# A change to a kernel

A Trainium2 kernel in Tile. Each change is traced through the code before it is run; then its result is given, and at the end why.

## The reference

~~~python
import jax, jax.numpy as jnp
from jax import lax
import numpy as np
D_MODEL = 1024
BATCH = 1
SEQ = 2048
DEPTH = 1
N_META = 16
ATT_HEAD_DIM = 128
ATT_HEADS = D_MODEL // ATT_HEAD_DIM
ATT_WIDTH = ATT_HEADS * ATT_HEAD_DIM
LRU_WIDTH = D_MODEL
LRU_BLOCK_DIM = 64
LRU_BLOCKS = LRU_WIDTH // LRU_BLOCK_DIM
MIX_WIDTH = ATT_WIDTH + LRU_WIDTH
IN_WIDTH = 4 * ATT_WIDTH + 2 * LRU_WIDTH
CONV_WIDTH = 4
LRU_C = 8.0
Q_BLOCK = 128
RMS_EPS = 1e-6
kernel_name = "hymba_stickbreak_rglru_hybrid"
def rmsnorm(x, g):
    xf = x.astype(jnp.float32)
    y = xf * lax.rsqrt(jnp.mean(xf * xf, axis=-1, keepdims=True) + RMS_EPS)
    return (y * g.astype(jnp.float32)).astype(x.dtype)
def stick_breaking_attention(q, k, v):
    B, T, _ = q.shape
    pad = Q_BLOCK - N_META
    Tp = T + pad
    nb = Tp // Q_BLOCK
    scale = 1.0 / np.sqrt(ATT_HEAD_DIM).astype(np.float32)
    def to_heads(t):
        t = jnp.pad(t.astype(jnp.float32), ((0, 0), (pad, 0), (0, 0)))
        return t.reshape(B, Tp, ATT_HEADS, ATT_HEAD_DIM).transpose(0, 2, 1, 3)
    qh, kh, vh = to_heads(q), to_heads(k), to_heads(v)
    q_blocks = qh.reshape(B, ATT_HEADS, nb, Q_BLOCK, ATT_HEAD_DIM).transpose(2, 0, 1, 3, 4)
    kpos = jnp.arange(Tp)
    def one_block(args):
        i, qi = args
        qpos = i * Q_BLOCK + jnp.arange(Q_BLOCK)
        mask = (kpos[None, :] < qpos[:, None]) & (kpos[None, :] >= pad)
        z = jnp.einsum('bhqd,bhkd->bhqk', qi, kh) * scale
        log_beta = jax.nn.log_sigmoid(z)
        log_1m = jnp.where(mask, log_beta - z, 0.0)
        suffix = lax.cumsum(log_1m, axis=3, reverse=True) - log_1m
        w = jnp.where(mask, jnp.exp(log_beta + suffix), 0.0)
        return jnp.einsum('bhqk,bhkd->bhqd', w, vh)
    o = lax.map(one_block, (jnp.arange(nb), q_blocks))
    o = o.transpose(1, 0, 3, 2, 4).reshape(B, Tp, ATT_WIDTH)[:, pad:]
    return o.astype(q.dtype)
def rglru_branch(x, conv_w, conv_b, gate_a_w, gate_a_b, gate_x_w, gate_x_b, lru_lambda):
    B, T, _ = x.shape
    xp = jnp.pad(x, ((0, 0), (CONV_WIDTH - 1, 0), (0, 0)))
    xc = conv_b + sum(xp[:, j:j + T] * conv_w[j] for j in range(CONV_WIDTH))
    xb = xc.reshape(B, T, LRU_BLOCKS, LRU_BLOCK_DIM)
    r = jax.nn.sigmoid(jnp.einsum('btni,nij->btnj', xb, gate_a_w).reshape(B, T, LRU_WIDTH) + gate_a_b)
    i = jax.nn.sigmoid(jnp.einsum('btni,nij->btnj', xb, gate_x_w).reshape(B, T, LRU_WIDTH) + gate_x_b)
    log_a = (LRU_C * r.astype(jnp.float32)) * jax.nn.log_sigmoid(lru_lambda.astype(jnp.float32))
    a = jnp.exp(log_a)
    b = jnp.sqrt(-jnp.expm1(2.0 * log_a)) * (i * xc).astype(jnp.float32)
    def combine(left, right):
        a1, b1 = left
        a2, b2 = right
        return a1 * a2, a2 * b1 + b2
    _, h = lax.associative_scan(combine, (a, b), axis=1)
    return h.astype(x.dtype)
def hybrid_layer(h, pre_g, post_g, w_in, w_out, att_out_g, lru_out_g, conv_w, conv_b,
                 gate_a_w, gate_a_b, gate_x_w, gate_x_b, lru_lambda):
    u = rmsnorm(h, pre_g)
    p = u @ w_in
    A = ATT_WIDTH
    q, k, v, g_att, x_lru, g_lru = jnp.split(p, [A, 2 * A, 3 * A, 4 * A, 4 * A + LRU_WIDTH], axis=-1)
    att = rmsnorm(stick_breaking_attention(q, k, v), att_out_g) * jax.nn.silu(g_att)
    lru = rglru_branch(x_lru, conv_w, conv_b, gate_a_w, gate_a_b, gate_x_w, gate_x_b, lru_lambda)
    lru = rmsnorm(lru, lru_out_g) * jax.nn.silu(g_lru)
    y = jnp.concatenate([att, lru], axis=-1) @ w_out
    return h + rmsnorm(y, post_g)
def setup_inputs(seed: int = 0) -> dict:
    key = jax.random.key(seed)
    ks = jax.random.split(key, 16)
    f32 = jnp.float32
    x = jax.random.normal(ks[0], (BATCH, SEQ, D_MODEL), f32)
    meta_tokens = jax.random.normal(ks[1], (N_META, D_MODEL), f32)
    pre_g = 1.0 + 0.02 * jax.random.normal(ks[2], (DEPTH, D_MODEL), f32)
    post_g = 1.0 + 0.02 * jax.random.normal(ks[3], (DEPTH, D_MODEL), f32)
    w_in = jax.random.normal(ks[4], (DEPTH, D_MODEL, IN_WIDTH), f32) * D_MODEL ** -0.5
    w_out = jax.random.normal(ks[5], (DEPTH, MIX_WIDTH, D_MODEL), f32) * MIX_WIDTH ** -0.5
    att_out_g = 1.0 + 0.02 * jax.random.normal(ks[6], (DEPTH, ATT_WIDTH), f32)
    lru_out_g = 1.0 + 0.02 * jax.random.normal(ks[7], (DEPTH, LRU_WIDTH), f32)
    conv_w = jax.random.normal(ks[8], (DEPTH, CONV_WIDTH, LRU_WIDTH), f32) * CONV_WIDTH ** -0.5
    conv_b = 0.1 * jax.random.normal(ks[9], (DEPTH, LRU_WIDTH), f32)
    gate_a_w = jax.random.normal(ks[10], (DEPTH, LRU_BLOCKS, LRU_BLOCK_DIM, LRU_BLOCK_DIM), f32) * LRU_BLOCK_DIM ** -0.5
    gate_a_b = 0.1 * jax.random.normal(ks[11], (DEPTH, LRU_WIDTH), f32)
    gate_x_w = jax.random.normal(ks[12], (DEPTH, LRU_BLOCKS, LRU_BLOCK_DIM, LRU_BLOCK_DIM), f32) * LRU_BLOCK_DIM ** -0.5
    gate_x_b = 0.1 * jax.random.normal(ks[13], (DEPTH, LRU_WIDTH), f32)
    a_c = jax.random.uniform(ks[14], (DEPTH, LRU_WIDTH), f32, 0.9, 0.999)
    a0 = a_c ** (1.0 / LRU_C)
    lru_lambda = jnp.log(a0) - jnp.log1p(-a0)
    return {"x": x, "meta_tokens": meta_tokens, "pre_g": pre_g, "post_g": post_g,
            "w_in": w_in, "w_out": w_out, "att_out_g": att_out_g, "lru_out_g": lru_out_g,
            "conv_w": conv_w, "conv_b": conv_b, "gate_a_w": gate_a_w, "gate_a_b": gate_a_b,
            "gate_x_w": gate_x_w, "gate_x_b": gate_x_b, "lru_lambda": lru_lambda}
def reference(x, meta_tokens, pre_g, post_g, w_in, w_out, att_out_g, lru_out_g, conv_w, conv_b,
              gate_a_w, gate_a_b, gate_x_w, gate_x_b, lru_lambda):
    B = x.shape[0]
    meta = jnp.broadcast_to(meta_tokens.astype(x.dtype)[None], (B, N_META, D_MODEL))
    h = jnp.concatenate([meta, x], axis=1)
    for l in range(DEPTH):
        h = hybrid_layer(h, pre_g[l], post_g[l], w_in[l], w_out[l], att_out_g[l], lru_out_g[l],
                         conv_w[l], conv_b[l], gate_a_w[l], gate_a_b[l], gate_x_w[l], gate_x_b[l],
                         lru_lambda[l])
    return h[:, N_META:]
_drawn_inputs = setup_inputs
def setup_inputs(seed=0):
    import zlib
    import numpy as np
    out = dict(_drawn_inputs(seed))
    spreads = {}
    factors = {'pre_g': 2.768,
     'post_g': 4.242,
     'att_out_g': 5.473,
     'lru_out_g': 5.939,
     'gate_a_b': 5.026,
     'gate_x_b': 3.06}
    for name, (base, spread) in spreads.items():
        noise = np.random.default_rng([zlib.crc32(name.encode()), seed]).standard_normal(out[name].shape)
        drawn = base * np.exp(spread * noise) if base else spread * noise
        out[name] = __import__('jax').numpy.asarray(drawn.astype(out[name].dtype))
    for name, factor in factors.items():
        out[name] = (out[name] * factor).astype(out[name].dtype)
    return out
~~~

## The kernel

This version passes the check below. Parts that the changes do not touch are left out, as marked.

~~~python
# ... lines 1 to 3 stand in the diff
from concourse import mybir
from concourse.masks import make_identity
F32 = mybir.dt.float32
F32R = mybir.dt.float32r
F16 = mybir.dt.float16
AF = mybir.ActivationFunctionType
ALU = mybir.AluOpType
AX = mybir.AxisListType
PSUM = bass.MemoryType.PSUM
DRAM = bass.MemoryType.DRAM
BF16 = mybir.dt.bfloat16
P = 128
D = 1024
KT = D // P
NM = 16
S = 2048
T = NM + S
H = 8
NQ = S // P
# ... lines 23 to 27 left out
VSC = 2.0 ** -21
WS = 16384.0
NB = 1 + 2 * NQ
CW, CB, GAB, GXB, LAM, LRG, ATG = 0, 32, 40, 48, 56, 64, 72
NPP = 80
# ... lines 33 to 41 left out
def segments(n):
    cols = NM + P * n
    m = -(-cols // 1024)
    base, extra = divmod(n, m)
    sizes = [base] * m
    for j in range(extra):
        sizes[m - 1 - j] += 1
    out, b = [], 0
    for j, s in enumerate(sizes):
        out.append((b, s, j == 0))
        b += s
    return out[::-1]
def hybrid_layer(nc, tc, I, out):
    import contextlib
    act, dve, pool, pe, sp = nc.scalar, nc.vector, nc.gpsimd, nc.tensor, nc.sync
# ... lines 57 to 59 left out
    dram = es.enter_context(tc.tile_pool(name="scratch", bufs=1, space=DRAM))
    al_d = [dram.tile([KT, P, 512], F32, name=f"al_d{g}") for g in range(4)]
    aa_d = [dram.tile([KT, P, 512], F32, name=f"aa_d{g}") for g in range(4)]
    yl_d = dram.tile([S, D], F32, name="yl_d")
    const = es.enter_context(tc.tile_pool(name="const", bufs=1))
    pp = const.tile([P, NPP], F32, name="pp")
# ... lines 66 to 70 left out
    nsp = const.tile([P, KT], F32, name="nsp")
    nsp_m = const.tile([P, KT], F32, name="nsp_m")
    nsp_m2 = const.tile([P, KT], F32, name="nsp_m2")
    rl = const.tile([P, NQ], F32, name="rl")
    ra = const.tile([P, NQ], F32, name="ra")
    acc_l = const.tile([P, S], F32, name="acc_l")
    acc_a = const.tile([P, S], F32, name="acc_a")
    prm = lambda base, j: pp[:, base + j:base + j + 1]
    kp = es.enter_context(tc.tile_pool(name="kqv", bufs=1))
    sg = es.enter_context(tc.tile_pool(name="seg", bufs=2))
    op = es.enter_context(tc.tile_pool(name="o", bufs=2))
    sm = es.enter_context(tc.tile_pool(name="small", bufs=4))
    psz = es.enter_context(tc.tile_pool(name="psz", bufs=2, space=PSUM))
    pso = es.enter_context(tc.tile_pool(name="pso", bufs=1, space=PSUM))
    p1 = contextlib.ExitStack()
    up = p1.enter_context(tc.tile_pool(name="u", bufs=1))
    wp = p1.enter_context(tc.tile_pool(name="w", bufs=2))
    st = p1.enter_context(tc.tile_pool(name="stage", bufs=4))
    p2 = contextlib.ExitStack()
    rp = p2.enter_context(tc.tile_pool(name="rows", bufs=4, side="right"))
    sl = p2.enter_context(tc.tile_pool(name="lstage", bufs=1, side="right"))
    psm = p1.enter_context(tc.tile_pool(name="psm", bufs=2, space=PSUM))
# ... lines 93 to 95 left out
    def frow():
        return sg.tile([P, 1040], F32, name="row", bufs=5)
    def row():
        return rp.tile([P, 1036], F32, name="lrow")
    def stage(tag):
        return (st if tag == "sa" else sl).tile([P, 512], F32, name=tag, bufs=2)
    def load_w(col, home=None, raw=None):
        if raw is None:
            raw = wp.tile([P, KT, P], F32, name="wraw", bufs=1)
        else:
            raw = raw[:, :D].rearrange("p (k c) -> p k c", k=KT)
        if home is None:
            wH = wp.tile([P, KT, P], F16, name="wH", bufs=3)
            wL = wp.tile([P, KT, P], F16, name="wL", bufs=3)
        else:
            wH, wL = (home.bitcast(F16)[:, x * D:(x + 1) * D].rearrange("p (k c) -> p k c", k=KT) for x in range(2))
        sp.dma_start(out=raw, in_=I["w_in"][col])
        m = sm.tile([P, 4], F32, name="wm", bufs=6)
# ... lines 114 to 119 stand in the diff
        dve.tensor_scalar(out=m[:, 1:2], in0=m[:, 1:2], scalar1=1e-30, scalar2=2.0 ** -W_EXP, op0=ALU.max, op1=ALU.mult)
        dve.tensor_scalar(out=m[:, 1:2].bitcast(I32), in0=m[:, 1:2].bitcast(I32), scalar1=0x7F800000, scalar2=None,
                          op0=ALU.bitwise_and)
        dve.reciprocal(out=m[:, 3:4], in_=m[:, 1:2])
# ... lines 124 to 131 stand in the diff
        for kt in range(KT):
            for a, b in ((wH, uH), (wH, uL), (wL, uH)):
# ... lines 134 to 140 stand in the diff
        return t
    def norm_tile(src, rows, t0):
        xt = frow()
        x2 = sg.tile([P, 1024], F32, name="w") if t0 // P % 2 else sg.tile([P, 1024], F32, name="wT", bufs=3)
        sp.dma_start(out=xt[:rows, :D], in_=src)
        ss = sm.tile([P, 1], F32, name="ss")
        act.activation(out=x2[:rows, :D], in_=xt[:rows, :D], func=AF.Square, accum_out=ss[:rows])
        act.activation(out=ss[:rows], in_=ss[:rows], func=AF.Sqrt, bias=eps[:rows], scale=1.0 / D)
        dve.reciprocal(out=ss[:rows], in_=ss[:rows])
        pool.tensor_tensor(out=xt[:rows, :D], in0=xt[:rows, :D], in1=pgt[:rows], op=ALU.mult)
        xh, xl = x2.bitcast(F16)[:, :D], x2.bitcast(F16)[:, D:2 * D]
# ... lines 152 to 154 left out
        if t0 < PE_T:
# ... lines 156 to 159 left out
            act.copy(out=uH[:, :, t0:t0 + rows], in_=z[:, 0, :, :rows])
            dve.tensor_copy(out=uL[:, :, t0:t0 + rows], in_=z[:, 1, :, :rows])
            return
        sp.dma_start_transpose(uH[:, :, t0:t0 + rows], xh[:rows])
        sp.dma_start_transpose(uL[:, :, t0:t0 + rows], xl[:rows])
    KV_CH = [(0, 144), (144, 384), (528, 512), (1040, 512), (1552, 512)]
    kqv = {}
# ... lines 167 to 187 stand in the diff
            kqv["vl"] = sm.tile([P, len(KV_CH)], F32, name="vl", bufs=2)
            kqv["vu"] = unscale(w, 1.0 / VSC)
        v = kqv["v"]
        c0, n = KV_CH[j]
        a = kp.tile([P, 1040], F32, name="va")
        if j == 0:
# ... lines 194 to 200 stand in the diff
        t = stage("sv").bitcast(F16).rearrange("p (x c) -> p x c", x=2)
        act.copy(out=t[:, 0, :n], in_=d)
        dve.tensor_tensor(out=t[:, 1, :n], in0=d, in1=t[:, 0, :n], op=ALU.subtract)
        o = 0
        if j == 0:
            tm = sm.tile([P, P], F16, name="tm", bufs=1)
            pool.memset(tm[:, 3 * NM:], 0.0)
            for x, y in enumerate((0, 0, 1)):
                dve.tensor_copy(out=tm[:, x * NM:(x + 1) * NM], in_=t[:, y, 0:NM])
            sp.dma_start_transpose(v[:, 0:1, :], tm)
            o = NM
        b0, nb = (c0 + o - NM) // P, (n - o) // P
        dve.tensor_scalar(out=kqv["vb"][:, b0:b0 + nb].unsqueeze(2),
                          in0=a[:, 1 + o:1 + n].rearrange("p (b c) -> p b c", c=P)[:, :, P - 1:P],
                          scalar1=kqv["vu"], scalar2=None, op0=ALU.mult)
        for x in range(2):
            sp.dma_start_transpose(v[:, 1 + x * NQ + b0:1 + x * NQ + b0 + nb, :], t[:, x, o:n])
    def z_scale(wq, wk):
# ... lines 219 to 274 stand in the diff
        dve.scalar_tensor_tensor(out=g[:, :n], in0=ps[:, :n], scalar=w, in1=g[:, :n], op0=ALU.mult, op1=ALU.mult)
        return g
    def att_out(h, g, o, vsc):
        cs = slice(g * 512, (g + 1) * 512)
        ot = op.tile([P, 512], F32, name="ot")
        for i in range(4):
            c = slice(i * P, (i + 1) * P)
            act.activation(out=ot[:, c], in_=o[:, c], func=AF.Identity, scale=vsc,
                           bias=kqv["vb"][:, 4 * g + i:4 * g + i + 1])
        sq = op.tile([P, 512], F32, name="sq", bufs=1)
        act.activation(out=sq, in_=ot, func=AF.Square)
        if h == 0:
            pool.tensor_scalar(out=acc_a[:, cs], in0=sq, scalar1=1.0, scalar2=0.0, op0=ALU.mult, op1=ALU.add)
        else:
            pool.tensor_tensor(out=acc_a[:, cs], in0=acc_a[:, cs], in1=sq, op=ALU.add)
# ... lines 290 to 301 stand in the diff
    X_CH = split_chunks(HT, 3)
    def decay():
        lam = pp[:, LAM:LAM + KT]
        y = sm.tile([P, KT], F32, name="y", bufs=1)
        s2 = sm.tile([P, KT], F32, name="s2", bufs=1)
        pol = sm.tile([P, KT], F32, name="pol", bufs=1)
        dve.scalar_tensor_tensor(out=y, in0=lam, scalar=-1.0, in1=lam, op0=ALU.mult, op1=ALU.min)
        act.activation(out=y, in_=y, func=AF.Exp)
        dve.tensor_scalar(out=s2, in0=y, scalar1=2.0, scalar2=None, op0=ALU.add)
# ... lines 311 to 320 left out
        dve.scalar_tensor_tensor(out=nsp, in0=pol, scalar=2.0, in1=y, op0=ALU.mult, op1=ALU.add)
        dve.tensor_scalar(out=nsp, in0=nsp, scalar1=8.0, scalar2=None, op0=ALU.mult)
        dve.tensor_scalar(out=nsp_m, in0=nsp, scalar1=-1.0, scalar2=None, op0=ALU.mult)
        dve.tensor_scalar(out=nsp_m2, in0=nsp, scalar1=-2.0, scalar2=None, op0=ALU.mult)
    def lru_gates_w(c):
        raw = sl.tile([P, 2, P], F32, name="graw", bufs=1)
        gH = sl.tile([P, 2, P], F32R, name="gH", bufs=1)
        gL = sl.tile([P, 2, P], F32R, name="gL", bufs=1)
        sp.dma_start(out=raw, in_=I["gates"][c])
# ... lines 330 to 336 stand in the diff
            if half == 0:
                pool.memset(xs[0][:, 0:3], 0.0)
# ... lines 339 to 400 stand in the diff
                n = min(512 - a, HT - o)
                dve.scalar_tensor_tensor(out=gt[:, a:a + n], in0=hs[half][:, o:o + n], scalar=prm(LRG, c),
                                         in1=gt[:, a:a + n], op0=ALU.mult, op1=ALU.mult)
                a += n
            sp.dma_start(out=al_d[g][c], in_=gt)
    def inv_rms(acc, i0, n, dst, home, pt):
        for g in range(i0, i0 + n, 4):
            b3 = home().bitcast(BF16)
            a = acc[:, g * P:g * P + 512]
            for x in range(3):
                part = b3[:, x * 512:(x + 1) * 512]
                act.copy(out=part, in_=a)
                if x < 2:
                    dve.tensor_tensor(out=a, in0=a, in1=part, op=ALU.subtract)
            for i in range(4):
                for x in range(3):
                    pe.matmul(out=pt[:, g + i:g + i + 1], lhsT=b3[:, x * 512 + i * P:x * 512 + (i + 1) * P], rhs=onesb[:, 0:1],
                              start=(x == 0), stop=(x == 2))
        s = slice(i0, i0 + n)
        act.activation(out=dst[:, s], in_=pt[:, s], func=AF.Sqrt, bias=eps, scale=1.0 / D)
        dve.reciprocal(out=dst[:, s], in_=dst[:, s])
    sp.dma_start(out=pp, in_=I["pp"])
# ... lines 423 to 427 left out
    sp.dma_start(out=pgt, in_=I["pre_g"])
    dve.tensor_reduce(out=gm[:, 0:1], in_=pgt, axis=AX.X, op=ALU.max, apply_absolute_value=True)
    dve.tensor_scalar(out=gm[:, 0:1], in0=gm[:, 0:1], scalar1=1e-15, scalar2=2.0 ** -U_EXP, op0=ALU.max, op1=ALU.mult)
    dve.tensor_scalar(out=ius.bitcast(I32), in0=gm[:, 0:1].bitcast(I32), scalar1=0x7F800000, scalar2=None,
                      op0=ALU.bitwise_and)
    dve.reciprocal(out=gm[:, 3:4], in_=ius)
    pool.tensor_scalar(out=pgt, in0=pgt, scalar1=gm[:, 3:4], scalar2=0.0, op0=ALU.mult, op1=ALU.add)
# ... lines 435 to 449 stand in the diff
    norm_tile(I["meta"], NM, 0)
    done, xdone, xs = 0, 0, []
    for j, (c0, n) in enumerate(KV_CH):
        while NM + P * done < c0 + n:
            norm_tile(I["x"][done * P:(done + 1) * P, :], P, NM + P * done)
            if done < 3:
                prefetch(row() if done == 2 else None, None if done == 2 else row())
            done += 1
        if j == 4:
            gw = lru_gates_w(0)
            hs = lru_mix(0, xs[:1], gw)
        if j == 0:
            wk = take("k0")
        elif j == 1:
            wv, wq, wx = take("v0"), take("q0"), take("xl0")
# ... lines 465 to 476 left out
    def load_wo(half, homes, c0=0, c1=KT):
        ws = []
        for c in range(c0, c1):
            raw = lw["ar"].tile([P, D], F32, name="araw")
            wH, wL = homes(c)
            sp.dma_start(out=raw, in_=I["w_out"][half * D + c * P:half * D + (c + 1) * P, :])
            act.copy(out=wH, in_=raw)
            dve.tensor_tensor(out=wL, in0=raw, in1=wH, op=ALU.subtract)
            ws.append((wH, wL))
        return ws
    lw = {}
    def load_early():
        lw["ar"] = es.enter_context(tc.tile_pool(name="ar", bufs=3, side="right"))
# ... lines 490 to 567 stand in the diff
    psy = es.enter_context(tc.tile_pool(name="psy", bufs=3, space=PSUM))
    def home_wo(c):
        pool = lw["wo"] if c < 2 else wo
        return tuple(pool.tile([P, D], F32R, name=f"wo{x}{c}") for x in "HL")
    def home_att(c):
        if c == 0:
            return tuple(kp.tile([P, D], F32R, name=n) for n in ("kH", "kL"))
        if c == 1:
            return tuple(kp.tile([P, D], F32R, name=n) for n in ("qH", "qL"))
# ... lines 577 to 582 left out
            return tuple(sg.tile([P, D], F32R, name="wT", bufs=3) for _ in range(2))
        return home_wo((8, 9, 0)[c - 5])
    def out_proj(src, tt, ws):
        raw = lw["ar"].tile([P, KT, P], F32, name="araw")
# ... lines 587 to 589 left out
        sp.dma_start(out=raw, in_=src[g][:, :, o * P:(o + 1) * P].rearrange("c p t -> p c t"))
        act.copy(out=aH, in_=raw)
        dve.tensor_tensor(out=aL, in0=raw, in1=aH, op=ALU.subtract)
        for half in range(2):
            ps = psy.tile([P, 512], F32, name="y")
            cs = slice(512 * half, 512 * half + 512)
            k = 0
            for c in range(KT):
                wH, wL = ws[c]
# ... lines 599 to 606 left out
        gt = op.tile([P, 512], F32, name="ot")
        for i in range(12 if g == 2 else 12, 4 * g + 4):
            attend(i, zs, o)
        ot = att_out(H - 1, g, o, vsc)
        att_gate(H - 1, g, None, None, ot, gt)
    for tt in range(NQ):
        for half, cs, ps in out_proj(al_d, tt, ws):
# ... lines 614 to 618 left out
    sp.dma_start(out=pg[:, :D], in_=I["post_g"])
    for tt in range(NQ):
        rs = slice(tt * P, (tt + 1) * P)
# ... lines 622 to 624 left out
        sp.dma_start(out=yl[:, :D], in_=yl_d[rs, :])
        sp.dma_start(out=xt[:, :D], in_=I["x"][rs, :])
        ss = sm.tile([P, 2], F32, name="ss")
        for half, cs, ps in out_proj(aa_d, tt, ws):
# ... lines 629 to 635 left out
        for half in range(2):
# ... lines 637 to 645 left out
    pp = np.concatenate([cw] + [col(f[n][0]) for n in ("conv_b", "gate_a_b", "gate_x_b", "lru_lambda",
                                                       "lru_out_g", "att_out_g")], axis=1)
    ga, gx = (f[n][0].reshape(KT, 2, 64, 64) for n in ("gate_a_w", "gate_x_w"))
    g = np.stack([np.concatenate([ga[:, 0], gx[:, 0]], axis=2), np.concatenate([gx[:, 1], ga[:, 1]], axis=2)], axis=2)
    gates = np.concatenate([g, g], axis=1)
# ... lines 651 to 675 left out
~~~

## The check

Each version is built for the chip and then run in the instruction-level simulator with its race detector on. The run must end, and the outputs must be finite and agree with the reference within bounds. A version can fail by a data race, a semaphore race, a deadlock, NaN or inf, wrong values, a read of memory that it has not written, or a refusal by the build. The simulator fills memory that was never written with NaN and refuses most reads of bytes that still belong to an earlier tile. Tile gives a tile its slot at its first write; tiles of one tag take their slots in the order in which the code first writes them, while other ready work may be reordered; a deadlock over slots is found when the kernel is built.

## Change 1, to the kernel above

~~~diff
--- before.py
+++ after.py
@@ -1,3 +1,4 @@
+import heapq
 import numpy as np
 import concourse.bass as bass
 import concourse.tile as tile
@@ -114,6 +115,7 @@
         dve.tensor_reduce(out=m[:, 0:1], in_=raw, axis=AX.XY, op=ALU.max, apply_absolute_value=True)
         dg = sm.tile([P, P], BF16, name="dg", bufs=1)
         dve.tensor_scalar(out=dg, in0=identb, scalar1=m[:, 0:1], scalar2=None, op0=ALU.mult)
+        yield
         ps = psm.tile([P, 512], F32, name="mm")
         pe.matmul(out=ps[:, :P], lhsT=onesb, rhs=dg, start=True, stop=True)
         dve.tensor_reduce(out=m[:, 1:2], in_=ps[:, :P], axis=AX.X, op=ALU.max)
@@ -124,8 +126,12 @@
         dve.tensor_scalar(out=m[:, 2:3], in0=m[:, 1:2], scalar1=ius, scalar2=None, op0=ALU.mult)
         act.activation(out=wH, in_=raw, func=AF.Copy, scale=m[:, 3:4])
         dve.scalar_tensor_tensor(out=wL, in0=raw, scalar=m[:, 3:4], in1=wH, op0=ALU.mult, op1=ALU.subtract)
-        return wH, wL, m[:, 2:3]
+        yield wH, wL, m[:, 2:3]
     def proj(w, c0, n):
+        for ps in proj_steps(w, c0, n):
+            pass
+        return ps
+    def proj_steps(w, c0, n):
         wH, wL, _ = w
         ps = psm.tile([P, 512], F32, name="mm")
         k = 0
@@ -134,7 +140,7 @@
                 pe.matmul(out=ps[:, :n], lhsT=a[:, kt, :], rhs=b[:, kt, c0:c0 + n],
                           start=(k == 0), stop=(k == 3 * KT - 1))
                 k += 1
-        return ps
+            yield ps
     def unscale(w, f):
         t = sm.tile([P, 1], F32, name="us", bufs=6)
         dve.tensor_scalar(out=t, in0=w[2], scalar1=f, scalar2=None, op0=ALU.mult)
@@ -167,21 +173,21 @@
     def pair(ps, n, hi, lo):
         act.activation(out=hi, in_=ps[:, :n], func=AF.Copy, scale=PSC)
         dve.scalar_tensor_tensor(out=lo, in0=ps[:, :n], scalar=PSC, in1=hi, op0=ALU.mult, op1=ALU.subtract)
-    def k_chunk(h, w, j):
+    def k_chunk(h, w, j, ps=None):
         if j == 0:
             kqv["kH"] = kp.tile([P, T], F16, name="kH")
             kqv["kL"] = kp.tile([P, T], F16, name="kL")
         c0, n = KV_CH[j]
-        pair(proj(w, c0, n), n, kqv["kH"][:, c0:c0 + n], kqv["kL"][:, c0:c0 + n])
-    def q_chunk(h, w, j):
+        pair(ps or proj(w, c0, n), n, kqv["kH"][:, c0:c0 + n], kqv["kL"][:, c0:c0 + n])
+    def q_chunk(h, w, j, ps=None):
         if j == 0:
             kqv["qH"] = kp.tile([P, S], F16, name="qH")
             kqv["qL"] = kp.tile([P, S], F16, name="qL")
         c0, n = KV_CH[j]
         if j == 0:
             c0, n = NM, n - NM
-        pair(proj(w, c0, n), n, kqv["qH"][:, c0 - NM:c0 - NM + n], kqv["qL"][:, c0 - NM:c0 - NM + n])
-    def v_chunk(h, w, j):
+        pair(ps or proj(w, c0, n), n, kqv["qH"][:, c0 - NM:c0 - NM + n], kqv["qL"][:, c0 - NM:c0 - NM + n])
+    def v_chunk(h, w, j, ps=None):
         if j == 0:
             kqv["v"] = kp.tile([P, NB, P], F16, name="v")
             kqv["vb"] = sm.tile([P, NQ], F32, name="vb", bufs=2)
@@ -194,7 +200,7 @@
             pool.memset(a[:, 0:1], 0.0)
         else:
             dve.tensor_copy(out=a[:, 0:1], in_=kqv["vl"][:, j - 1:j])
-        act.activation(out=a[:, 1:n + 1], in_=proj(w, c0, n)[:, :n], func=AF.Copy, scale=VSC)
+        act.activation(out=a[:, 1:n + 1], in_=(ps or proj(w, c0, n))[:, :n], func=AF.Copy, scale=VSC)
         dve.tensor_copy(out=kqv["vl"][:, j:j + 1], in_=a[:, n:n + 1])
         d = a[:, 520:520 + n]
         pool.tensor_tensor(out=d, in0=a[:, 0:n], in1=a[:, 1:n + 1], op=ALU.subtract)
@@ -219,56 +225,68 @@
         t = sm.tile([P, 1], F32, name="zs", bufs=2)
         dve.tensor_scalar(out=t, in0=wq[2], scalar1=wk[2], scalar2=-SCALE / PSC ** 2, op0=ALU.mult, op1=ALU.mult)
         return t
-    def attend(i, zs, o):
-        kH, kL, qH, qL, v = (kqv[n] for n in ("kH", "kL", "qH", "qL", "v"))
-        qs = slice(i * P, i * P + P)
-        ocol = slice((i % 4) * P, (i % 4) * P + P)
-        segs = segments(i + 1)
-        prev = None
-        for si, (b0, nb, meta) in enumerate(segs):
-            s0 = 0 if meta else NM + P * b0
-            m0 = NM if meta else 0
-            L = P * nb + m0
-            parts = 1 if L <= 512 else 2
-            n = L // parts
-            z = psz.tile([P, 2, 512], F32, name="z")
-            for a in range(parts):
-                c = slice(s0 + a * n, s0 + (a + 1) * n)
+    class Seg:
+        def __init__(self, i, si, b0, nb, meta, n):
+            self.i, self.si, self.b0, self.nb, self.meta, self.last = i, si, b0, nb, meta, si == n - 1
+            self.m0 = NM if meta else 0
+            self.s0 = 0 if meta else NM + P * b0
+            self.L = P * nb + self.m0
+        def scores(self):
+            kH, kL, qH, qL = (kqv[n] for n in ("kH", "kL", "qH", "qL"))
+            qs = slice(self.i * P, self.i * P + P)
+            self.parts = 1 if self.L <= 512 else 2
+            n = self.n = self.L // self.parts
+            self.z = z = psz.tile([P, 2, 512], F32, name="z")
+            for a in range(self.parts):
+                c = slice(self.s0 + a * n, self.s0 + (a + 1) * n)
                 for x, (l, r) in enumerate(((qH, kH), (qH, kL), (qL, kH))):
                     pe.matmul(out=z[:, a, :n], lhsT=l[:, qs], rhs=r[:, c], start=(x == 0), stop=(x == 2))
-            om = frow()
-            act.activation(out=om[:, :L].rearrange("p (a c) -> p a c", a=parts), in_=z[:, :parts, :n], func=AF.Sigmoid,
-                           scale=zs)
-            if si == 0:
+        def products(self, zs, prev):
+            L, nb, m0, om = self.L, self.nb, self.m0, frow()
+            act.activation(out=om[:, :L].rearrange("p (a c) -> p a c", a=self.parts), in_=self.z[:, :self.parts, :self.n],
+                           func=AF.Sigmoid, scale=zs)
+            if self.si == 0:
                 pool.affine_select(out=om[:, L - P:L], in_=om[:, L - P:L], pattern=[[-1, P]],
                                    compare_op=ALU.is_gt, fill=1.0, base=0, channel_multiplier=1)
             dve.tensor_tensor_scan(out=om[:, 0:L][:, ::-1], data0=om[:, 0:L][:, ::-1], data1=om[:, 0:L][:, ::-1],
-                                   initial=WS if si == 0 else prev, op0=ALU.mult, op1=ALU.bypass)
-            prev = om[:, 0:1]
-            nt = 2 * nb + (1 if meta else 0)
+                                   initial=WS if self.si == 0 else prev, op0=ALU.mult, op1=ALU.bypass)
+            nt = 2 * nb + (1 if self.meta else 0)
             w = sg.tile([P, 16 * P], F16, name="w", bufs=2)
-            r0 = P if meta else 0
+            r0 = P if self.meta else 0
             hi, lo = w[:, r0:r0 + nb * P], w[:, r0 + nb * P:r0 + 2 * nb * P]
-            if meta:
+            if self.meta:
                 pool.memset(w[:, 3 * NM:P], 0.0)
                 mv = w[:, 0:4 * NM].rearrange("p (x c) -> p x c", c=2 * NM)
                 act.copy(out=mv[:, :, 0:NM], in_=om[:, 0:NM].unsqueeze(1).broadcast_to([P, 2, NM]))
                 dve.tensor_tensor(out=w[:, NM:2 * NM], in0=om[:, 0:NM], in1=w[:, 0:NM], op=ALU.subtract)
             act.copy(out=hi, in_=om[:, m0:L])
             dve.tensor_tensor(out=lo, in0=om[:, m0:L], in1=hi, op=ALU.subtract)
-            wT = sg.tile([P, 16, P], F16, name="wT", bufs=3)
-            sp.dma_start_transpose(wT[:, :nt, :], w[:, :nt * P])
+            self.wT = sg.tile([P, 16, P], F16, name="wT", bufs=3)
+            sp.dma_start_transpose(self.wT[:, :nt, :], w[:, :nt * P])
+            self.t0 = nt - 2 * nb
+            return om[:, 0:1]
+        def output(self, o):
+            v, wT, nb, b0 = kqv["v"], self.wT, self.nb, self.b0
             prods = []
-            if meta:
+            if self.meta:
                 prods.append((v[:, 0, :], wT[:, 0, :]))
-            t0 = nt - 2 * nb
             for b in range(nb):
                 vH, vL = v[:, 1 + b0 + b, :], v[:, 1 + NQ + b0 + b, :]
-                tH, tL = wT[:, t0 + b, :], wT[:, t0 + nb + b, :]
+                tH, tL = wT[:, self.t0 + b, :], wT[:, self.t0 + nb + b, :]
                 prods += [(vH, tH), (vH, tL), (vL, tH)]
+            c = slice((self.i % 4) * P, (self.i % 4) * P + P)
             for x, (l, r) in enumerate(prods):
-                pe.matmul(out=o[:, ocol], lhsT=l, rhs=r, start=(si == 0 and x == 0),
-                          stop=(si == len(segs) - 1 and x == len(prods) - 1))
+                pe.matmul(out=o[:, c], lhsT=l, rhs=r, start=(self.si == 0 and x == 0),
+                          stop=(self.last and x == len(prods) - 1))
+    def tile_segs(i):
+        segs = segments(i + 1)
+        return [Seg(i, si, *t, len(segs)) for si, t in enumerate(segs)]
+    def attend(i, zs, o):
+        prev = None
+        for sg_ in tile_segs(i):
+            sg_.scores()
+            prev = sg_.products(zs, prev)
+            sg_.output(o)
     def silu(ps, n, w, tag):
         g = stage(tag)
         act.activation(out=g[:, :n], in_=ps[:, :n], func=AF.Sigmoid, scale=w)
@@ -290,12 +308,12 @@
         return ot
     def att_gate_early(h, g, w, us):
         sp.dma_start(out=aa_d[g][h], in_=silu(proj(w, NM + 512 * g, 512), 512, us, "sa"))
-    def att_gate(h, g, w, us, ot, gt=None):
+    def att_gate(h, g, w, us, ot, gt=None, ps=None):
         if w is None:
             gt = gt or stage("sa")
             sp.dma_start(out=gt, in_=aa_d[g][h])
         else:
-            gt = silu(proj(w, NM + 512 * g, 512), 512, us, "sa")
+            gt = silu(ps or proj(w, NM + 512 * g, 512), 512, us, "sa")
         dve.scalar_tensor_tensor(out=gt, in0=ot, scalar=prm(ATG, h), in1=gt, op0=ALU.mult, op1=ALU.mult)
         sp.dma_start(out=aa_d[g][h], in_=gt)
     HT = T // 2
@@ -330,7 +348,7 @@
         act.copy(out=gH, in_=raw)
         dve.tensor_tensor(out=gL, in0=raw, in1=gH, op=ALU.subtract)
         return gH, gL
-    def lru_x(c, m, w, us, xs):
+    def lru_x(c, m, w, us, xs, ps=None):
         half, j = divmod(m, 3)
         if j == 0:
             xs.append(row())
@@ -339,62 +357,80 @@
             else:
                 dve.tensor_copy(out=xs[1][:, 0:3], in_=xs[0][:, HT:HT + 3])
         a, n = X_CH[j]
-        ps = proj(w, half * HT + a, n)
+        ps = ps or proj(w, half * HT + a, n)
         act.activation(out=xs[half][:, 3 + a:3 + a + n], in_=ps[:, :n], func=AF.Copy, scale=us)
-    def lru_mix(c, xs, gw, left=None):
-        xcs, rs, ss = [], [], []
-        for xl in xs:
-            xc = row()
+    class Mix:
+        def __init__(self, c, xs, gw, left=None):
+            self.c, self.xs, self.gw, self.left, self.xcs, self.rs, self.cs = c, xs, gw, left, [], [], {}
+        def conv(self, m):
+            c, xl, xc = self.c, self.xs[m], row()
+            self.xcs.append(xc)
             dve.tensor_scalar(out=xc[:, :HT], in0=xl[:, 0:HT], scalar1=prm(CW, 4 * c), scalar2=prm(CB, c),
                               op0=ALU.mult, op1=ALU.add)
             for j in range(1, 4):
                 dve.scalar_tensor_tensor(out=xc[:, :HT], in0=xl[:, j:j + HT], scalar=prm(CW, 4 * c + j),
                                          in1=xc[:, :HT], op0=ALU.mult, op1=ALU.add)
-            R = frow()
-            for a, n in X_CH:
-                gH, gL = gw
-                for blk in range(2):
-                    own, oth = (slice(0, 64), slice(64, P))[::1 - 2 * blk]
-                    cs = sl.tile([P, X_CH[0][1]], F32R, name=f"cs{blk}", bufs=1)
-                    act.copy(out=cs[own, :n], in_=xc[own, a:a + n])
-                    dve.tensor_tensor(out=cs[oth, :n], in0=xc[own, a:a + n], in1=cs[own, :n], op=ALU.subtract)
-                    ps = psm.tile([P, 512], F32, name="gg", bufs=1)
-                    pe.matmul(out=ps[:, :n], lhsT=gH[:, blk, :], rhs=cs[:, :n], start=True, stop=False)
-                    pe.matmul(out=ps[:, :n], lhsT=gL[:, blk, :], rhs=cs[:, :n], start=False, stop=True)
-                    act.activation(out=R[own, a:a + n], in_=ps[own, :n], func=AF.Sigmoid, bias=pp[own, GAB + c:GAB + c + 1])
-                    act.activation(out=xl[own, a:a + n], in_=ps[oth, :n], func=AF.Sigmoid, bias=pp[oth, GXB + c:GXB + c + 1])
-            pool.tensor_tensor(out=xc[:, :HT], in0=xc[:, :HT], in1=xl[:, :HT], op=ALU.mult)
-            xcs.append(xc)
-            rs.append(R)
-        for R in rs:
-            s = frow()
-            act.activation(out=s[:, :HT], in_=R[:, :HT], func=AF.Tanh, scale=nsp[:, c:c + 1])
-            ss.append(s)
-        for xl, R, s in zip(xs, rs, ss):
-            act.activation(out=xl[:, :HT], in_=R[:, :HT], func=AF.Exp, scale=nsp_m[:, c:c + 1])
-            act.activation(out=R[:, :HT], in_=R[:, :HT], func=AF.Exp, scale=nsp_m2[:, c:c + 1])
-            dve.scalar_tensor_tensor(out=s[:, :HT], in0=R[:, :HT], scalar=1.0, in1=s[:, :HT], op0=ALU.add, op1=ALU.mult)
-        for s in ss:
-            act.activation(out=s[:, :HT], in_=s[:, :HT], func=AF.Sqrt)
-        for a_t, xc, s in zip(xs, xcs, ss):
-            half = 0 if left is None else 1
-            pool.tensor_tensor(out=xc[:, :HT], in0=xc[:, :HT], in1=s[:, :HT], op=ALU.mult)
-            init = left[:, HT - 1:HT] if half else 0.0
-            left = xc
-            dve.tensor_tensor_scan(out=xc[:, :HT], data0=a_t[:, :HT], data1=xc[:, :HT], initial=init,
-                                   op0=ALU.mult, op1=ALU.add)
-            act.activation(out=s[:, :HT], in_=xc[:, :HT], func=AF.Square)
-            lo = 0 if half else NM
-            dst = acc_l[:, half * HT + lo - NM:half * HT + HT - NM]
-            if c == 0:
-                pool.tensor_scalar(out=dst, in0=s[:, lo:HT], scalar1=1.0, scalar2=0.0, op0=ALU.mult, op1=ALU.add)
-            else:
-                pool.tensor_tensor(out=dst, in0=dst, in1=s[:, lo:HT], op=ALU.add)
-        return xcs
-    def lru_gate(c, w, us, hs):
-        for g in range(4):
+        def gate_in(self, m, k):
+            (a, n), blk = X_CH[k // 2], k % 2
+            own, oth = (slice(0, 64), slice(64, P))[::1 - 2 * blk]
+            xc = self.xcs[m]
+            self.cs[m, k] = cs = sl.tile([P, X_CH[0][1]], F32R, name=f"cs{blk}", bufs=1)
+            act.copy(out=cs[own, :n], in_=xc[own, a:a + n])
+            dve.tensor_tensor(out=cs[oth, :n], in0=xc[own, a:a + n], in1=cs[own, :n], op=ALU.subtract)
+        def gate_out(self, m, k):
+            (a, n), blk, c = X_CH[k // 2], k % 2, self.c
+            own, oth = (slice(0, 64), slice(64, P))[::1 - 2 * blk]
+            if k == 0:
+                self.rs.append(frow())
+            cs, R, xl = self.cs.pop((m, k)), self.rs[m], self.xs[m]
+            gH, gL = self.gw
+            ps = psm.tile([P, 512], F32, name="gg", bufs=1)
+            pe.matmul(out=ps[:, :n], lhsT=gH[:, blk, :], rhs=cs[:, :n], start=True, stop=False)
+            pe.matmul(out=ps[:, :n], lhsT=gL[:, blk, :], rhs=cs[:, :n], start=False, stop=True)
+            act.activation(out=R[own, a:a + n], in_=ps[own, :n], func=AF.Sigmoid, bias=pp[own, GAB + c:GAB + c + 1])
+            act.activation(out=xl[own, a:a + n], in_=ps[oth, :n], func=AF.Sigmoid, bias=pp[oth, GXB + c:GXB + c + 1])
+            if k == 5:
+                xc = self.xcs[m]
+                pool.tensor_tensor(out=xc[:, :HT], in0=xc[:, :HT], in1=xl[:, :HT], op=ALU.mult)
+        def ends(self):
+            c, ss, left = self.c, [], self.left
+            for R in self.rs:
+                s = frow()
+                act.activation(out=s[:, :HT], in_=R[:, :HT], func=AF.Tanh, scale=nsp[:, c:c + 1])
+                ss.append(s)
+            for xl, R, s in zip(self.xs, self.rs, ss):
+                act.activation(out=xl[:, :HT], in_=R[:, :HT], func=AF.Exp, scale=nsp_m[:, c:c + 1])
+                act.activation(out=R[:, :HT], in_=R[:, :HT], func=AF.Exp, scale=nsp_m2[:, c:c + 1])
+                dve.scalar_tensor_tensor(out=s[:, :HT], in0=R[:, :HT], scalar=1.0, in1=s[:, :HT], op0=ALU.add, op1=ALU.mult)
+            for s in ss:
+                act.activation(out=s[:, :HT], in_=s[:, :HT], func=AF.Sqrt)
+            for a_t, xc, s in zip(self.xs, self.xcs, ss):
+                half = 0 if left is None else 1
+                pool.tensor_tensor(out=xc[:, :HT], in0=xc[:, :HT], in1=s[:, :HT], op=ALU.mult)
+                init = left[:, HT - 1:HT] if half else 0.0
+                left = xc
+                dve.tensor_tensor_scan(out=xc[:, :HT], data0=a_t[:, :HT], data1=xc[:, :HT], initial=init,
+                                       op0=ALU.mult, op1=ALU.add)
+                act.activation(out=s[:, :HT], in_=xc[:, :HT], func=AF.Square)
+                lo = 0 if half else NM
+                dst = acc_l[:, half * HT + lo - NM:half * HT + HT - NM]
+                if c == 0:
+                    pool.tensor_scalar(out=dst, in0=s[:, lo:HT], scalar1=1.0, scalar2=0.0, op0=ALU.mult, op1=ALU.add)
+                else:
+                    pool.tensor_tensor(out=dst, in0=dst, in1=s[:, lo:HT], op=ALU.add)
+            return self.xcs
+    def lru_mix(c, xs, gw, left=None):
+        mix = Mix(c, xs, gw, left)
+        for m in range(len(xs)):
+            mix.conv(m)
+            for k in range(6):
+                mix.gate_in(m, k)
+                mix.gate_out(m, k)
+        return mix.ends()
+    def lru_gate(c, w, us, hs, gs=range(4), ps=None):
+        for g in gs:
             t0 = NM + 512 * g
-            gt = silu(proj(w, t0, 512), 512, us, "sl")
+            gt = silu(ps or proj(w, t0, 512), 512, us, "sl")
             a = 0
             while a < 512:
                 half, o = divmod(t0 + a, HT)
@@ -435,15 +471,26 @@
     ctile = {"q": 0, "k": 8, "v": 16, "ga": 24, "xl": 32, "gl": 40}
     order = ["k0", "v0", "q0", "xl0"]
     for h in range(H):
-        order += [f"gl{h}", f"ga{h}"][::1 if h else -1]
+        order += [f"{x}{h}" for x in ("gl", "ga")]
         if h + 1 < H:
-            order += [f"{x}{h + 1}" for x in ("xl", "k", "v", "q")]
+            order += [f"{x}{h + 1}" for x in ("xl", "k", "q", "v")]
+    order[4:7] = ["xl1", "ga0", "gl0"]
     loaded, cursor = {}, [0]
     def prefetch(home=None, raw=None):
         if cursor[0] < len(order):
             o = order[cursor[0]]
-            loaded[o] = load_w(ctile[o[:-1]] + int(o[-1]), home, raw)
             cursor[0] += 1
+            parts = load_w(ctile[o[:-1]] + int(o[-1]), home, raw)
+            next(parts)
+            loaded[o] = next(parts)
+    def prefetch_steps():
+        o = order[cursor[0]]
+        cursor[0] += 1
+        parts = load_w(ctile[o[:-1]] + int(o[-1]))
+        next(parts)
+        def rest():
+            loaded[o] = next(parts)
+        clk.at(LAG_W, rest)
     def take(name):
         return loaded.pop(name)
     prefetch()
@@ -490,78 +537,219 @@
         lw["wo"] = es.enter_context(tc.tile_pool(name="woe", bufs=1, side="right"))
         return load_wo(1, lambda c: tuple(lw["wo"].tile([P, D], F32R, name=f"wo{x}{c}") for x in "HL"), 0, 2)
     NJ = len(KV_CH)
-    def lru_first(c):
-        w = take(f"xl{c}")
-        us = unscale(w, 1.0)
-        prefetch()
-        xs = []
-        for m in range(6):
-            lru_x(c, m, w, us, xs)
-        return xs
+    class Clock:
+        def __init__(self):
+            self.t, self.todo, self.n = 0.0, [], 0
+        def at(self, dt, f):
+            heapq.heappush(self.todo, (self.t + dt, self.n, f))
+            self.n += 1
+        def run(self):
+            while self.todo and self.todo[0][0] <= self.t:
+                heapq.heappop(self.todo)[2]()
+        def flush(self):
+            while self.todo:
+                t, _, f = heapq.heappop(self.todo)
+                self.t = max(self.t, t)
+                f()
+    clk = Clock()
+    LAG_W = 14.0
+    def task(w, c0, n, after):
+        for ps in proj_steps(w, c0, n):
+            clk.t += 3 * n / 2400
+            yield
+        after(ps)
+    def call(f):
+        f()
+        return
+        yield
+    def mix_steps(mix, m, lag, gap, then=None):
+        mix.conv(m)
+        mix.gate_in(m, 0)
+        mix.gate_in(m, 1)
+        def out(k):
+            mix.gate_out(m, k)
+            clk.t += 0.3
+            if k + 2 < 6:
+                mix.gate_in(m, k + 2)
+            if k < 5:
+                clk.at(gap, lambda: out(k + 1))
+            elif then:
+                clk.at(gap, then)
+        clk.at(lag, lambda: out(0))
+    def weave(h, zs, vsc, fill, fill_us):
+        segs = [x for i in range(NQ) for x in tile_segs(i)]
+        cost = [3.1 * x.L / 1000 + 1.2 for x in segs]
+        pe_us = sum((3 * x.L + 3 * P * x.nb) / 2400 for x in segs)
+        pace = (fill_us + pe_us) / sum(cost)
+        due, nz, no, prev, o = clk.t, 0, 0, None, None
+        ready = []
+        while no < len(segs):
+            clk.run()
+            if no < nz and segs[no].i < len(vready) and clk.t >= max(ready[no], vready[segs[no].i]):
+                x = segs[no]
+                if x.i % 4 == 0 and x.si == 0:
+                    o = pso.tile([P, 512], F32, name="o")
+                x.output(o)
+                clk.t += 3 * P * x.nb / 2400
+                no += 1
+                if x.i % 4 == 3 and x.last:
+                    ots[h, x.i // 4] = att_out(h, x.i // 4, o, vsc)
+                continue
+            if nz < len(segs) and clk.t >= due and nz - no < 4:
+                x = segs[nz]
+                x.scores()
+                prev = x.products(zs, prev if x.si else None)
+                clk.t += 3 * x.L / 2400
+                ready.append(clk.t + 8.0 + 0.0048 * x.L)
+                due = max(due, clk.t - 6.0) + pace * cost[nz]
+                nz += 1
+                continue
+            if fill and next(fill[0], 0) == 0:
+                fill.pop(0)
+            elif not fill:
+                t = [max(ready[no], vready[segs[no].i])] if no < nz else []
+                if nz < len(segs) and nz - no < 4:
+                    t.append(due)
+                if clk.todo:
+                    t.append(clk.todo[0][0])
+                clk.t = max(clk.t, min(t))
+    ots, nxt, vready = {}, {}, []
+    def head_tasks(h):
+        c = h + 1
+        wv, wg, wl = (lambda: cur["v"]), (lambda: cur["ga"]), (lambda: cur["gl"])
+        def start(x, name):
+            def f():
+                cur[x] = take(name)
+                cur["u" + x] = unscale(cur[x], 1.0)
+            return call2(f)
+        def ga(g):
+            return late(lambda: task(cur["ga"], NM + 512 * g, 512,
+                                     lambda ps: gate_when(h, g, ps)))
+        def gl(g):
+            return late(lambda: task(cur["gl"], NM + 512 * g, 512,
+                                     lambda ps: lru_gate(h, None, cur["ugl"], cur["hs"], [g], ps)))
+        def xl(m):
+            half, j = divmod(m, 3)
+            a, n = X_CH[j]
+            return late(lambda: task(cur["xl"], half * HT + a, n,
+                                     lambda ps: lru_x(c, m, None, cur["uxl"], nxt["xs"], ps)))
+        def v(j):
+            def after(ps):
+                v_chunk(h, cur["v"], j, ps)
+                vready[:] += [clk.t + 9.0] * (KV_CH[j][1] // P)
+            return late(lambda: task(cur["v"], *KV_CH[j], after))
+        def conv(m):
+            def f():
+                if m == 0:
+                    nxt["mix"] = Mix(c, nxt["xs"], lru_gates_w(c))
+                    mix_steps(nxt["mix"], 0, 12.0, 4.0)
+            return call2(f)
+        f = []
+        vready.clear()
+        if h:
+            f += [v(j) for j in range(NJ)]
+            f += [call2(prefetch_steps)]
+            f += [start("gl", f"gl{h}"), start("ga", f"ga{h}")]
+            f += [gl(0), gl(1), ga(0), gl(2), gl(3), call2(prefetch_steps), ga(1)]
+            f += [start("xl", f"xl{c}"), xl(0), xl(1), xl(2), ga(2), ga(3), call2(prefetch_steps)]
+            f += [conv(0), xl(3), xl(4), xl(5), call2(prefetch_steps)]
+        else:
+            vready[:] = [0.0] * NQ
+            f += [start("xl", "xl1"), xl(0), xl(1), start("ga", "ga0"), ga(0), xl(2), xl(3), ga(1), xl(4), xl(5),
+                  call2(prefetch_steps), start("gl", "gl0"), gl(0), gl(1), ga(2), ga(3), call2(prefetch_steps),
+                  gl(2), gl(3), call2(prefetch_steps), conv(0)]
+        return f
+    def call2(f):
+        def g():
+            f()
+            return
+            yield
+        return g()
+    def late(f):
+        yield from f()
+    def gate_when(h, g, ps):
+        gt = silu(ps, 512, cur["uga"], "sa")
+        def f():
+            if (h, g) not in ots:
+                clk.at(1.0, f)
+                return
+            ot = ots.pop((h, g))
+            dve.scalar_tensor_tensor(out=gt, in0=ot, scalar=prm(ATG, h), in1=gt, op0=ALU.mult, op1=ALU.mult)
+            sp.dma_start(out=aa_d[g][h], in_=gt)
+        f()
+    def between(h):
+        cur["k"] = take(f"k{h}")
+        mix = nxt["mix"]
+        done = []
+        def end():
+            cur["hs"] = mix.ends()
+            done.append(1)
+        def second():
+            if len(mix.rs) == 1 and not mix.cs:
+                mix_steps(mix, 1, 6.0, 2.6, end)
+            else:
+                clk.at(1.0, second)
+        clk.at(0.0, second)
+        f = [late(lambda j=j: task(cur["k"], *KV_CH[j], lambda ps: k_chunk(h, cur["k"], j, ps))) for j in range(NJ)]
+        f += [call2(lambda: cur.__setitem__("q", take(f"q{h}"))), call2(prefetch_steps)]
+        f += [late(lambda j=j: task(cur["q"], *KV_CH[j], lambda ps: q_chunk(h, cur["q"], j, ps))) for j in range(NJ)]
+        while f:
+            clk.run()
+            if next(f[0], 0) == 0:
+                f.pop(0)
+        prefetch_steps()
+        cur["v"] = take(f"v{h}")
     prefetch()
     prefetch()
-    for h in range(H):
-        if h:
-            hs = lru_mix(h, xs, lru_gates_w(h))
-        else:
-            hs += lru_mix(0, xs[1:], gw, hs[0])
-        if h:
-            wk = take(f"k{h}")
-            prefetch()
-            for j in range(NJ):
-                k_chunk(h, wk, j)
-            wv = take(f"v{h}")
-            prefetch()
-            for j in range(NJ):
-                v_chunk(h, wv, j)
-            wq = take(f"q{h}")
-            prefetch()
-            for j in range(NJ):
-                q_chunk(h, wq, j)
-        else:
-            wg = take("ga0")
-            prefetch()
-            for g in range(4):
-                att_gate_early(0, g, wg, unscale(wg, 1.0))
+    prefetch()
+    hs += lru_mix(0, xs[1:], gw, hs[0])
+    cur = {"v": wv, "k": wk, "q": wq, "hs": hs}
+    with tc.manual_schedule(engines={mybir.EngineType.PE}):
+        for h in range(H - 1):
+            if h:
+                between(h)
+            zs = z_scale(cur["q"], cur["k"])
+            vsc = unscale(cur["v"], 1.0 / (VSC * WS))
+            nxt["xs"] = []
+            fill = head_tasks(h)
+            weave(h, zs, vsc, fill, 82.0 if h else 61.5)
+            while fill:
+                clk.run()
+                if next(fill[0], 0) == 0:
+                    fill.pop(0)
+            if h == 0:
+                cur["v"] = None
+        between(H - 1)
+        clk.flush()
+    wv, wq, wk, hs = cur["v"], cur["q"], cur["k"], cur["hs"]
+    for h in (H - 1,):
+        for j in range(NJ):
+            v_chunk(h, wv, j)
         zs = z_scale(wq, wk)
         vsc = unscale(wv, 1.0 / (VSC * WS))
-        last = h == H - 1
+        last = True
         def gates():
             wl = take(f"gl{h}")
-            prefetch()
             lru_gate(h, wl, unscale(wl, 1.0), hs)
-            if h == 0:
-                return None, None
             wg = take(f"ga{h}")
-            usg = unscale(wg, 1.0)
-            prefetch()
-            return wg, usg
+            return wg, unscale(wg, 1.0)
         ots = []
-        for g in range(4):
+        for g in range(2):
             o = pso.tile([P, 512], F32, name="o")
             for i in range(4 * g, 4 * g + 4):
                 attend(i, zs, o)
             ots.append(att_out(h, g, o, vsc))
-            if g == 1:
-                wg, usg = gates()
-                if last:
-                    inv_rms(acc_l, 0, NQ, rl, row, psm.tile([P, 512], F32, name="mm"))
-                    break
-            if g:
-                att_gate(h, g - 1, wg, usg, ots[g - 1])
-        if last:
-            for g in range(2):
-                att_gate(h, g, wg, usg, ots[g])
-            p2.close()
-            early = load_early()
-            o = pso.tile([P, 512], F32, name="o")
-            for i in range(8, 12):
-                attend(i, zs, o)
-            for g in range(2, 4):
-                att_gate_early(h, g, wg, usg)
-        else:
-            att_gate(h, 3, wg, usg, ots[3])
-            xs = lru_first(h + 1)
+        wg, usg = gates()
+        inv_rms(acc_l, 0, NQ, rl, row, psm.tile([P, 512], F32, name="mm"))
+        for g in range(2):
+            att_gate(h, g, wg, usg, ots[g])
+        p2.close()
+        early = load_early()
+        o = pso.tile([P, 512], F32, name="o")
+        for i in range(8, 12):
+            attend(i, zs, o)
+        for g in range(2, 4):
+            att_gate_early(h, g, wg, usg)
     p1.close()
     wo = es.enter_context(tc.tile_pool(name="wo", bufs=1))
     at = es.enter_context(tc.tile_pool(name="a", bufs=2))
~~~

### Trace

1. Hunks in order.
- `heapq` is imported.
- `load_w` becomes a two-part generator, split before its `mm` matmul.
- `proj` wraps `proj_steps`, which yields after each kt.
- `k_chunk`, `q_chunk`, `v_chunk`, `att_gate`, `lru_x` and `lru_gate` accept a finished `ps`.
- `attend` becomes `Seg` (tags z, row, w, wT, o).
- `lru_mix` becomes `Mix` (lrow, row, cs0/cs1, gg).
- `order` changes, and `prefetch_steps` is added.
- The head loop becomes `weave`, `between`, `head_tasks` and a model clock, with PE under `tc.manual_schedule`. The last head stays direct.

2. Weight order and takes.
- The list is k0 v0 q0 xl0, then `order[4:7] = ["xl1", "ga0", "gl0"]`, then k1 q1 v1 gl1 ga1 xl2 k2 q2 v2, and so on, ending gl7 ga7.
- The prologue loads four and three more `prefetch()` calls load xl1, ga0, gl0.
- Weave 0 issues three (k1, q1, v1). Each `between` issues two (gl, ga). Each later weave issues four (xl, k, q, v).
- `between(7)` takes the last two, so `order[cursor[0]]` never overruns.

3. Is a weight taken before its `rest()` has run, 14 µs later?
- A 512-column projection advances the clock 8 × 0.64 = 5.1 µs.
- v1 is issued at the end of fill 0 and taken after k and q, about 41 µs later.
- ga1 is issued at the end of `between(1)` and taken after five v chunks, about 20.6 µs.
- xl2 has five projections before its take.
- ga7 is run by `clk.flush()`. Every `loaded.pop` therefore finds its key.

4. Slots of `wH`/`wL` (3).
- k1 follows the last read of xl1, q1 follows ga(3), and v1 follows gl(3).
- Later, gl takes the slot of k, ga that of q, xl that of v, then k takes gl's, q takes ga's and v takes xl's. Each `rest` stands after the last matmul of the weight it displaces.
- `wraw` and `dg` have one slot each. From q2 to v2 there may be only xl(3..5), 10.3 µs, so the DMA into v2's raw tile can be traced before q2's last reader.
- q2's remaining chain is one matmul, DVE and ACT work, none of which needs v2. The DMA waits for the slot and no cycle forms.

5. `wm` has six slots. gl0 is the seventh tile and needs the slot of an earlier one; k0's last reader is `z_scale`, traced later. That reader needs only the m tiles of q0 and k0, on DVE, so it can run first. In steady state the tile six earlier has had its reader traced: xl1's before gl1, and k1's, `z_scale`, before k2. For `us`, vsc(h) is last read by `att_out(h, 3)`, already traced when vu(h+1) is written.

6. Segments. `nz - no < 4` allows four scored segments, while `wT` has three slots. Does PE block? Scores write only z, and z is freed by the sigmoid into `row`. The fourth transpose waits for the first segment's `output`, and PE issues no fifth score before that output. The fourth `w` sits in one of two slots. No edge leads from output 1 to the fourth transpose.

7. v under the weave.
- For h ≥ 1, `output` reads `kqv["v"]` of the new head. The test `segs[no].i < len(vready)` keeps it behind `v_chunk`.
- Chunk counts 144//128, 384//128, 4, 4, 4 give 1+3+4+4+4 = 16.
- The old v has no reader left, since `weave` ends only at `no == len(segs)`. Likewise kH/qH are rewritten in `between`, after all scores.

8. `sa`, `ot` and `o` under the fixed PE order.
- The danger is that ga(2) needs an `sa` slot held by a gate waiting for ot0, with ot0's matmuls later on PE.
- There are 26 segments, with cost 54.8 + 31.2 = 86, and PE time 43.8 µs. Pace is 1.22 for h=0 and 1.46 after.
- Group 0 costs 9, so ot0 falls near 20–25 µs. ga(2) comes after at least 41 µs of fill (h=0) or 60 µs (later). ot1 is near 45 µs, before ga(3).
- The other way, ot2 needs gate 0. For h ≥ 1, ga(0) follows v, gl(0), gl(1), near 50 µs, and ot2 is near 85 µs. ot3 needs gate 1, near 75 µs, and comes after 120 µs. The next head's ot0 and ot1 need gates 2 and 3: gate 2 is traced within the weave, and gate 3, polled by `clk.at(1.0, f)`, runs early in `between`.
- No cycle is found.

9. `Mix` and the rows.
- `conv(0)` runs before xl(3), and `gate_out` overwrites `xs[0]`. Does the halo copy read damaged columns? The chunks end at HT = 1032, and the copy reads 1032..1034, which stay intact. The conv reads are traced before the sigmoids.
- At weave start the four lrow slots hold xs(h) and hs(h). xs(h) ends with `ends()`, and hs(h) is read last in gl(3), which precedes the next xs in h ≥ 1. In h=0 the two old xs slots suffice until gl(3), and `conv(0)` follows.
- `cs{blk}` has one slot. `gate_out(k)` pops it before `gate_in(k + 2)` writes.

10. Is `cur["hs"]` new when gl(0) reads it? The first half ends about 12 + 20 + 2 µs after `conv(0)`. `second` sees `len(mix.rs) == 1 and not mix.cs`, and the second half takes about 22–26 µs. That totals about 60 µs. `between` gives 41 µs, v 20.6 µs and gl(0) 5 µs plus attention work, about 75–80 µs. The value is in time, and for head 7 the flush completes it.

11. `row` has five slots. R0 and R1 can be held while `om` tiles rotate. Their end needs only gate matmuls and s0/s1, making four held and one `om`. The next `om` waits for the exps, which need no `om`. The chain through `prev` closes without a later PE instruction.

12. PSUM: z 4 banks, o 1, mm 2, gg 1, eight in all, unchanged. A `rest()` inside an open projection takes the second `mm` slot, a different bank, so its `start=True` clears no foreign bits. The Trainium skill states that `first_mm` clears its own 2 KiB bank. A seg's o group opens and closes in column order with no foreign group between.

13. Generators: `next(..., 0) == 0` pops only at exhaustion, because `task` yields None. `acc_a` and `acc_l` keep their head order. Lines 465 to 476 are left out; whether k0, v0, q0 and xl0 are all consumed there is not visible.

14. Weighing: no certain fault was found. The riskiest access is the early `sa` tile in `gate_when`, held across PE work in a fixed order; it closes because ga(2) is placed after group 0's outputs. The remaining risk is a slot deadlock from the manual PE order. The forecast is a pass.

Verdict before the run: it passes the check (chance of passing: 77 in 100).

### Result

The version gave wrong values.

~~~text
output 0 (1, 2048, 1024): relative error 1.693e-01 (under 2e-2 is asked for); farthest at (0, 77, 633): -13.75154972076416 for 0.7240251898765564
~~~

## Trying a fix

The message gives relative error 1.693e-01 on output 0, farthest at (0, 77, 633), -13.75 for 0.724. Row 77 lies in query block 0. No step of the trace found this. In `q_chunk`, `if j == 0` turns (0, 144) into (16, 128), and the fallback `proj(w, c0, n)` projects tokens 16..143. The new list in `between` instead runs `task(cur["q"], *KV_CH[j], ...)`, so at j = 0 `ps` holds tokens 0..143. `pair` then reads `ps[:, :128]`, tokens 0..127, into queries 0..127: each is the projection of the token 16 places earlier, in heads 1 to 7. The scores of block 0 are wrong while its mask is not. The repair must project from `NM` for that chunk. Doing so in the task keeps `q_chunk` whole. The k and v tasks want all 144 columns; the xl, ga and gl tasks start at the right ones.

~~~diff
--- before.py
+++ after.py
@@ -693,5 +693,6 @@
         f = [late(lambda j=j: task(cur["k"], *KV_CH[j], lambda ps: k_chunk(h, cur["k"], j, ps))) for j in range(NJ)]
         f += [call2(lambda: cur.__setitem__("q", take(f"q{h}"))), call2(prefetch_steps)]
-        f += [late(lambda j=j: task(cur["q"], *KV_CH[j], lambda ps: q_chunk(h, cur["q"], j, ps))) for j in range(NJ)]
+        f += [late(lambda j=j: task(cur["q"], *(KV_CH[j] if j else (NM, KV_CH[0][1] - NM)),
+                                    lambda ps: q_chunk(h, cur["q"], j, ps))) for j in range(NJ)]
         while f:
             clk.run()
~~~

The j = 0 task now projects 128 columns from token 16, exactly what `q_chunk` copies, so queries 0..127 of heads 1 to 7 match their tokens. No tile, slot or PSUM bank is added. The model clock advances 8 × 3 × 16 / 2400 = 0.16 µs less per head, which may move a deferred step by one place in PE order; the margins of tens of microseconds absorb that. What remains is a second value fault hidden behind the first, such as a stale `cur["hs"]`, which the recount does not show. Chance of passing: 92 in 100.

The patched version passed the check.

The run confirms that this line alone caused the wrong values; the patched version was not run on a chip. It cures the fault and gives up nothing of the change: the steps stay interleaved. Slicing `ps` by `NM` inside `q_chunk` would mend it too. "the margins of tens of microseconds absorb that" is false for at least one: step 3 gives ga1 about 20.6 µs against the 14 of `LAG_W`, some 6.6 µs, which still exceeds the 0.16 µs.

## Why change 1 failed

The rule comes from the code alone: the columns that the consumer reads from `ps` must hold the tokens under whose positions it stores them. Before the change, `q_chunk` handed its adjusted `c0, n` to `proj` itself, so the two could not differ. The columns read from `ps` had all been written, so they brought in no NaN from unwritten memory. The instructions themselves compute the shifted values, so a chip would return wrong numbers too.

The trace in hindsight. No step visited `q_chunk` at j = 0. Step 1 only lists that the chunk functions "accept a finished `ps`". Step 3 counts q projections as time, step 7 checks chunk sizes for v, and step 13 checks how generators end. It was assumed that a `ps` made from `KV_CH[j]` equals the one that each function used to make for itself.

Setting the arguments of each new `task` call beside those of the `proj` call that it replaces, for j = 0 as well, would have shown the difference. Head 0's q chunks are consumed in left-out lines.

The trace named no second fault, and the run of the patched version showed none. One count in step 3 is wrong without consequence: six projections, not five, stand between the issue of xl2 and its take, namely gl(0), gl(1), ga(0), gl(2), gl(3) and ga(1). Step 14's forecast of a pass was wrong.

To carry over. When a change moves a computation from callee to caller, compare the argument range at the new call with the one the callee used after its own adjustments, for every index with a special case, above all the first chunk.
